# A change to a kernel

A Trainium2 kernel in raw Bass. Each change is traced through the code before it is run; then its result is given, and at the end why.

## The inputs

From the reference program:

~~~python
D_MODEL = 2048
BATCH = 1
SEQ = 256
DEPTH = 2
DEC_BATCH = 8
DEC_SEQ = 4
PAST_LEN = 1024
PAGE_SIZE = 128
D_A = D_MODEL // 2
A_GROUPS = 8
A_CHUNK = 128
B_HEADS = 8
B_HEAD_DIM = (D_MODEL // 2) // B_HEADS
D_B = B_HEADS * B_HEAD_DIM
MOBA_BLOCK = 256
MOBA_TOPK = 3
Q_BLOCK = 128
D_C = D_MODEL
CONV_W = 31
N_AB = (DEPTH + 1) // 2
N_CONV = DEPTH // 2
EPS = 1e-6
NEG = -1e30
kernel_name = 'hybrid_chunkmlp_moba_conformer_decode_step'
_drawn_inputs = setup_inputs
def setup_inputs(seed: int = 0) -> dict:
    key = jax.random.key(seed)
    ks = jax.random.split(key, 32)
    f = jnp.float32
    n_pages = PAST_LEN // PAGE_SIZE
    n_phys = (DEC_BATCH * n_pages * 5) // 4
    nrm = lambda k, s, sc: jax.random.normal(k, s, f) * sc
    d_ab_in = 3 * D_A + 4 * D_B
    perm = jax.random.permutation(ks[5], n_phys)[:DEC_BATCH * n_pages]
    return {
        'x_prompt': nrm(ks[0], (BATCH, SEQ, D_MODEL), 1.0),
        'x_sample': nrm(ks[1], (DEC_BATCH, DEC_SEQ, D_MODEL), 1.0),
        'cache_b_k': nrm(ks[2], (N_AB, n_phys, PAGE_SIZE, B_HEADS, B_HEAD_DIM), 1.0),
        'cache_b_v': nrm(ks[3], (N_AB, n_phys, PAGE_SIZE, B_HEADS, B_HEAD_DIM), 1.0),
        'state_c_conv': nrm(ks[4], (N_CONV, DEC_BATCH, CONV_W - 1, D_C), 0.5),
        'page_table': perm.reshape(DEC_BATCH, n_pages).astype(jnp.int32),
        'c_prompt': nrm(ks[6], (BATCH, D_MODEL), 1.0),
        'c_sample': nrm(ks[7], (DEC_BATCH, D_MODEL), 1.0),
        'ada_w': nrm(ks[8], (DEPTH, D_MODEL, 3 * D_MODEL), 0.5 * D_MODEL ** -0.5),
        'ada_b': nrm(ks[9], (DEPTH, 3 * D_MODEL), 0.01),
        'norm_g': 1.0 + nrm(ks[10], (DEPTH, D_MODEL), 0.05),
        'ab_w_in': nrm(ks[11], (N_AB, D_MODEL, d_ab_in), D_MODEL ** -0.5),
        'a_ln_g': 1.0 + nrm(ks[12], (N_AB, D_A), 0.05),
        'a_ln_b': nrm(ks[13], (N_AB, D_A), 0.05),
        'a_ws': nrm(ks[14], (N_AB, A_GROUPS, A_CHUNK, A_CHUNK), A_CHUNK ** -0.5),
        'a_bs': 1.0 + nrm(ks[15], (N_AB, A_GROUPS, A_CHUNK), 0.1),
        'ab_w_out': nrm(ks[16], (N_AB, D_A + D_B, D_MODEL), (D_A + D_B) ** -0.5),
        'c_w_in': nrm(ks[17], (N_CONV, D_MODEL, 3 * D_C), D_MODEL ** -0.5),
        'c_conv_w': nrm(ks[18], (N_CONV, CONV_W, D_C), CONV_W ** -0.5),
        'c_conv_b': nrm(ks[19], (N_CONV, D_C), 0.01),
        'c_ln_g': 1.0 + nrm(ks[20], (N_CONV, D_C), 0.05),
        'c_ln_b': nrm(ks[21], (N_CONV, D_C), 0.05),
        'c_w_out': nrm(ks[22], (N_CONV, D_C, D_MODEL), D_C ** -0.5),
        'final_norm_g': 1.0 + nrm(ks[23], (D_MODEL,), 0.05),
    }
def setup_inputs(seed=0):
    import zlib
    import numpy as np
    out = dict(_drawn_inputs(seed))
    spreads = {}
    factors = {'ada_b': 3.653, 'a_bs': 5.728, 'c_conv_b': 8.0, 'c_ln_g': 8.0, 'c_ln_b': 8.0}
    for name, (base, spread) in spreads.items():
        noise = np.random.default_rng([zlib.crc32(name.encode()), seed]).standard_normal(out[name].shape)
        drawn = base * np.exp(spread * noise) if base else spread * noise
        out[name] = __import__('jax').numpy.asarray(drawn.astype(out[name].dtype))
    for name, factor in factors.items():
        out[name] = (out[name] * factor).astype(out[name].dtype)
    return out
~~~

## The kernel

This version passes the check below. Parts that the changes do not touch are left out, as marked.

~~~python
from contextlib import ExitStack
import concourse.bass as bass
from concourse import mybir
F32 = mybir.dt.float32
F32R = mybir.dt.float32r
I32 = mybir.dt.int32
ACT = mybir.ActivationFunctionType
ALU = mybir.AluOpType
AX = mybir.AxisListType
P = 128
D = 2048
KC = D // P
SEQ = 256
NS, DS = 8, 4
SR0 = SEQ
R = SEQ + NS * DS
HEADS, HD = 8, 128
# ... lines 18 to 23 left out
CW = 31
HALO = CW - 1
NC9 = 1 + NS
EPS = 1e-6
NEG = -1e30
QSCALE = HD ** -0.5
SLOPES = [2.0 ** (-8.0 * (h + 1) / HEADS) for h in range(HEADS)]
PAIRS_QKV, PAIRS_REST, PAIRS_OUT, PAIRS_AB, PAIRS_Z = 12, 16, 8, 16, 8
P_AB = PAIRS_QKV + PAIRS_REST + PAIRS_OUT
# ... lines 33 to 39 stand in the diff
def trunk(nc, x_prompt, x_sample, cache_k, cache_v, state_conv, page_table, c_prompt, c_sample, ada_w, ada_b,
          norm_g, ab_w_in, a_ln_g, a_ln_b, a_ws, a_bs, ab_w_out, c_w_in, c_conv_w, c_conv_b, c_ln_g, c_ln_b,
          c_w_out, final_norm_g, y_prompt, y_sample, k_prompt, v_prompt, k_sample, v_sample, a_v_sample,
          conv_prompt, conv_sample):
    ada_v = ada_w.rearrange("l (k p) n -> l p k n", p=P)
    win_v = ab_w_in[0].rearrange("(k p) n -> p k n", p=P)
# ... lines 46 to 50 left out
    xp_v = x_prompt[0]
    xs_v = x_sample.rearrange("s i d -> (s i) d")
# ... lines 53 to 59 left out
    with ExitStack() as ctx:
        def sb(name, shape, dt=F32):
            return ctx.enter_context(nc.sbuf_tensor(name, shape, dt))
        def sem(name):
            return ctx.enter_context(nc.semaphore(name))
        XT = sb("XT", [P, KC, R])
        HH = sb("HH", [P, KC, R], F32R)
        HL = sb("HL", [P, KC, R], F32R)
        NACT = 56 * R
        ACTS = sb("ACTS", [P, NACT])
        WRAW = sb("WRAW", [P, 4, 4, 256])
        WHI = sb("WHI", [P, 4, 4, 256], F32R)
        WLO = sb("WLO", [P, 4, 4, 256], F32R)
        XR = sb("XR", [P, 4, 2048])
        CT = sb("CT", [P, KC, 32])
        ADA = sb("ADA", [P, 48, NC9])
        VT = sb("VT", [P, 208])
        IDENT = sb("IDENT", [P, P])
        ONES = sb("ONES", [P, P])
        SCR = sb("SCR", [P, 3 * R])
        CWT = sb("CWT", [P, KC, CW])
        RT = sb("RT", [P, 4])
        PS = ctx.enter_context(nc.psum_tensor("PS", [P, 8, 512], F32))
        ACC = [0, 1, 2, 3]
# ... lines 84 to 90 stand in the diff
        V_ALNG, V_ALNB = VT[:, 32:40], VT[:, 40:48]
        V_CB, V_CLNG, V_CLNB = VT[:, 48:64], VT[:, 64:80], VT[:, 80:96]
        V_FIN = VT[:, 96:112]
        V_ADAB = VT[:, 112:208]
        def A(lo, n, parts=P):
            return ACTS[0:parts, lo:lo + n]
        def chunks(first, n):
            return A(first * R, n * R).rearrange("p (c r) -> p c r", r=R)
        Q, K, V = chunks(0, 8), chunks(8, 8), chunks(16, 8)
        U, VA = chunks(32, 8), chunks(40, 8)
        KSM = A(15744, 160)
# ... lines 102 to 106 left out
        QROW, SLROW, SLOFF = KSM[:, 90:91], KSM[:, 91:92], KSM[:, 92:96]
        OMASK = KSM[:, 96:160].rearrange("p (b n) -> p b n", b=2)
# ... lines 109 to 117 stand in the diff
        ROWSEED = A(13824, P)
# ... lines 119 to 142 left out
        GP = SEQ + HALO + NS * EXPOS
        GLU = A(0, KC * GP).rearrange("p (c n) -> p c n", n=GP)
        Y = HF
        STROW = [GLU[0:120, :, HALO + P * t:HALO + P * t + P] for t in range(2)]
        EX = A(HOFF + KC * R, EXPOS * TAPROWS).rearrange("p (o l) -> p o l", l=TAPROWS)
# ... lines 148 to 154 stand in the diff
        s_setup_pe = sem("setup_transposed")
        s_setup_cp = sem("setup_copied")
        s_silu, s_crow = sem("cond_silu"), sem("cond_loaded")
# ... lines 158 to 164 left out
            "final_by_dve", "y_stored"))
# ... lines 166 to 175 stand in the diff
        s_act, s_dve, s_pool = sem("act_chain"), sem("dve_chain"), sem("pool_chain")
        s_stat, s_root = sem("statistic_ready"), sem("root_ready")
        s_rowt, s_rowc, s_rowc2 = sem("kv_rows_turned"), sem("kv_rows_copied"), sem("kv_rows_out")
        s_qs = sem("q_scaled")
# ... lines 180 to 203 left out
        xt_tr, xt_cp, acc_part = sem("x_turned"), sem("x_copied"), sem("partial_sums_taken")
        x_sq, x_diag, x_rb, s_sc = sem("x_row_squares"), sem("x_factors_spread"), sem("x_factors_summed"), sem("scale_ready")
        s_cw, s_cwt = sem("conv_weights_loaded"), sem("conv_weights_turned")
        s_xn = sem("x_times_factor")
# ... lines 208 to 215 left out
        def link(eng, who, ins):
            chain_n[who] += 1
            ins.then_inc(chain_sem[who], 1)
            eng.wait_ge(chain_sem[who], chain_n[who])
        def bc(ap, shape):
            return ap.to_broadcast(shape)
        def part(ap):
            return ap.rearrange("p c (s i) -> p c s i", i=DS)
        def store(eng, dst, src):
# ... lines 225 to 232 stand in the diff
                return win_v, 4 * (i % 4), 256 * col
# ... lines 234 to 243 stand in the diff
                act.wait_ge(w_used, i - 3)
            act.activation(WHI[:, i % 4], WRAW[:, i % 4], ACT.Copy).then_inc(w_hi, 1)
        def lo(eng, i):
            c = i % 4
            eng.wait_ge(w_hi, i + 1)
            eng.tensor_tensor(WLO[:, c], WRAW[:, c], WHI[:, c].bitcast(F32), ALU.subtract).then_inc(w_lo[c], 1)
        def product(pe, i, kk, n, k, banks, start, stop, read=None):
            c, out = i % 4, PS[:, banks[n], 0:R]
            whi, wlo = WHI[:, c, kk, n * P:(n + 1) * P], WLO[:, c, kk, n * P:(n + 1) * P]
            first = pe.matmul(out, whi, HH[:, k, :], start=start, stop=False)
            if read is not None:
                first.then_inc(read, 1)
            pe.matmul(out, whi, HL[:, k, :], start=False, stop=False)
            return pe.matmul(out, wlo, HH[:, k, :], start=False, stop=stop)
# ... lines 258 to 264 stand in the diff
                pe.wait_ge(w_lo[i % 4], i // 4 + 1)
            last = product(pe, i, kk, g % 2, 4 * c + kk, bank_pair(job), c == 0 and kk == 0, c == 3 and kk == 3, read)
            if g == 7:
                last.then_inc(w_used, 1)
        def rest_chunk(pe, n):
            for g in range(8):
                rest_part(pe, n, g)
# ... lines 272 to 278 stand in the diff
                pe.wait_ge(s_hl, KC + k + 1)
                for n in range(2):
                    last = product(pe, i, kk, n, k, bank_pair(q), h == 0 and kk == 0, h == 1 and kk == 3)
            last.then_inc(w_used, 1)
            if block is not None:
                ada_sum(pe, 16 + block, block, M1)
        def load_pair(sp, p, w_v, col):
            for c in range(4):
                sp.wait_ge(w_lo[c], p)
                sp.dma_start(WRAW[:, c], w_v[:, 4 * c:4 * c + 4, col:col + 256]).then_inc(w_raw[c], 16)
# ... lines 289 to 294 left out
        def products(pe, p, parity, inputs, turn=None):
            pe.wait_ge(acc_free, JO + p - 1)
            for c in range(4):
# ... lines 298 to 303 left out
                last.then_inc(w_used, 1)
                if c == 1 and turn is not None:
                    final_turn(pe, turn)
        def need(x, c):
            return 32 * min(x, 16) + 64 * max(0, min(x, 32) - 16) + 32 * max(0, x - 32)
# ... lines 309 to 315 stand in the diff
                             ada_v[layer, :, k:k + 2, col:col + 512]).then_inc(x_rdy[c], 16)
        def load_ada4(sp, x, a):
            for c in range(4):
                load_ada(sp, x, a, c)
        def ada_quarter(pe, x, a, bank, c):
            if a and c == 0:
                pe.wait_ge(ada_done, a)
            pe.wait_ge(x_rdy[c], need(x + 1, c))
            for kk in range(4):
                src = XR[:, c, kk * 512:(kk + 1) * 512].rearrange("p (m j b) -> p j m b", m=4, j=4)
                for j in range(4):
                    dst = PS[32 * j:32 * j + 32, bank, 0:P].rearrange("p (m b) -> p m b", m=4)
                    last = pe.matmul(dst, CT[:, 4 * c + kk, :], src[:, j],
                                     start=c == 0 and kk == 0, stop=c == 3 and kk == 3)
            last.then_inc(x_used[c], 1)
        def ada_sum(pe, x, a, bank, between=None):
            for c in range(4):
                ada_quarter(pe, x, a, bank, c)
# ... lines 334 to 376 stand in the diff
            link(dve, "dve", dve.tensor_tensor(sc, sc, bc(V_NORM[:, 16 * layer:16 * layer + 16].unsqueeze(2), [P, 16, NC9]), ALU.mult))
        def add_gated(dve, used, parity, n, seq):
            dve.wait_ge(w_used, used)
# ... lines 380 to 390 left out
            dve.tensor_tensor(xs, acc, xs, ALU.add).then_inc(s_res, 1)
            dve.wait_ge(s_res, seq + 1)
            dve.sem_inc(acc_free, 1)
        def root(act, n):
            act.wait_ge(s_stat, n)
            act.activation(RB, RB, ACT.Sqrt).then_inc(s_root, 1)
        def lo_part(dve, src, k, dst, count):
# ... lines 398 to 409 stand in the diff
                            (a_ln_b.rearrange("l (k p) -> (l k) p", p=P), 8),
                            (c_conv_b.rearrange("l (k p) -> (l k) p", p=P), 16),
# ... lines 412 to 441 stand in the diff
                pe.wait_ge(xt_cp, k - 3)
            for t, rows in ((0, P), (1, P), (2, NS * DS)):
# ... lines 444 to 522 stand in the diff
                link(dve, "dve", dve.tensor_scalar(OTMP[:, b, :], IOTA4, QROW, None, ALU.is_le))
            link(dve, "dve", dve.tensor_tensor(OTMP, OTMP, OMASK, ALU.mult))
            link(dve, "dve", dve.tensor_scalar(OTMP, OTMP, -NEG, NEG, ALU.mult, ALU.add))
            for n in range(NBLK):
                dve.tensor_scalar(SLOFF[:, n:n + 1], SLROW, float(BLOCK * n), None, ALU.mult)
# ... lines 528 to 551 stand in the diff
            pool.affine_select(out=IDENT[:], in_=IDENT[:], compare_op=ALU.not_equal, fill=1.0, base=0,
                               pattern=[[-1, P]], channel_multiplier=1).then_inc(s_ident, 1)
            pool.memset(ONES[:], 1.0).then_inc(s_ident, 1)
            pool.memset(RT[:, 3:4], EPS)
            pool.memset(RT[:, 0:3], 1.0).then_inc(s_ident, 1)
# ... lines 557 to 569 left out
                    last = pool.memset(OMASK[32 * j:32 * j + 32, b, DS * s:DS * s + DS], 1.0)
# ... lines 571 to 576 stand in the diff
                                         allow_small_or_imprecise_dtypes=True))
            pool.affine_select(out=PMASK[:, 0:P], in_=PMASK[:, 0:P], compare_op=ALU.is_ge, fill=-1e33, base=0,
                               pattern=[[-1, P]], channel_multiplier=1)
# ... lines 580 to 653 stand in the diff
# ... lines 654 to 656 left out
        def row_fill(pe, f):
            t, rt, half = FILLS[f]
            rows = P if rt < 2 else NS * DS
# ... lines 660 to 715 left out
        def prompt_out(pe, g):
# ... lines 717 to 724 left out
            pe.matmul(PS[:, M3, P:2 * P], v0, pt[:, P:2 * P], start=True, stop=False)
# ... lines 726 to 740 stand in the diff
            pe.wait_ge(ada_done, 12)
# ... lines 742 to 801 left out
        def prompt_take(dve, g):
            dve.wait_ge(s_po, g + 1)
            dve.tensor_copy(Q[:, g, 0:SEQ], PS[:, M3, 0:SEQ]).then_inc(s_pf, 1)
        def prompt_dve(dve):
            row_copy(dve, 7).then_inc(s_rowc2, 1)
# ... lines 807 to 816 stand in the diff
# ... lines 817 to 899 left out
        def k_pe(pe):
# ... lines 901 to 930 left out
# ... lines 931 to 937 stand in the diff
            act.wait_ge(zt_rdy, x + 1)
            act.sem_inc(acc_free, 1)
# ... lines 940 to 960 left out
        def row_exp(act, b):
            act.wait_ge(s_max, b + 1)
            act.activation(SROW, SROW, ACT.Exp, bias=NMAX, accum_out=ZSUM).then_inc(s_exp, 1)
        def k_act(act):
            act.wait_ge(s_kv, 16 * 5)
            act.wait_ge(s_po, HEADS)
            for u in range(8):
                for c in range(4):
                    k_save(act, u, c, 0)
                    if c % 2 == 0:
                        hi(act, 67 + 2 * u + c // 2)
# ... lines 972 to 978 stand in the diff
# ... lines 979 to 1163 left out
                    last.then_inc(g_vt, 1)
# ... lines 1165 to 1171 stand in the diff
            act.wait_ge(w_used, 109 + k // 4)
            act.wait_ge(zt_use, 5 + k // 2)
            act.activation(HH[:, k, :], VA[:, k, :], ACT.Copy).then_inc(s_hh, 1)
# ... lines 1175 to 1212 left out
        def mix_samples(dve):
# ... lines 1214 to 1216 left out
            for s in range(DS):
# ... lines 1218 to 1222 left out
                if s:
                    link(dve, "dve", dve.tensor_tensor(MIXS[:, :, :, s:], MIXS[:, :, :, s:], MIXT[:, :, :, s:], ALU.add))
# ... lines 1225 to 1231 stand in the diff
            va = VA[:, 2 * x:2 * x + 2, :]
# ... lines 1233 to 1433 left out
        def norm1_act(act):
# ... lines 1435 to 1446 left out
            act.wait_ge(w_used, 4 * P_AB)
            for k in range(KC):
                if k == 2:
                    state_copy(act, 5)
                if k == 4:
                    hi(act, 4 * P_AB + 2)
                    state_copy(act, 6)
# ... lines 1454 to 1460 stand in the diff
            dve.wait_ge(s_root, 3)
            dve.reciprocal(rb, RB).then_inc(s_stat, 1)
            dve.wait_ge(s_stat, 3)
            def samples(q):
                hs = HF[:, 4 * q:4 * q + 4, SR0:R]
# ... lines 1466 to 1792 left out
        def out1_dve(dve):
# ... lines 1794 to 1817 left out
            dst, src, rows, rt = row_view(9)
            dve.tensor_scalar(dst, src, RT[:, 0:1], None, ALU.mult).then_inc(f_end0, 1)
            dve.tensor_scalar(YROW[2][:, 0:1536], YROW[2][:, 0:1536], RT[0:NS * DS, 2:3], None, ALU.mult)
            dst, src, rows, rt = row_view(11)
            dve.tensor_scalar(dst, src, RT[0:rows, 2:3], None, ALU.mult).then_inc(f_end0, 1)
        def out1_pool(pool):
# ... lines 1824 to 1827 left out
            for s in range(NS):
# ... lines 1829 to 1844 stand in the diff
# ... lines 1845 to 1976 left out
~~~

## The check

Each version is built for the chip and then run in the instruction-level simulator with its race detector on. The run must end, and the outputs must be finite and agree with the reference within bounds. A version can fail by a data race, a semaphore race, a deadlock, NaN or inf, wrong values, a read of memory that it has not written, or a refusal by the build. The simulator fills memory that was never written with NaN and refuses most reads of bytes that still belong to an earlier tile. The race detector takes semaphore waits and drains, with what follows from them, as order. Queue order serves between TensorE's matmuls and transposes, except in the row-tile case below; on another engine it does not order a compute instruction's write after an earlier compute instruction's read, whatever the distance. It also counts as data races, when nothing orders them, two engines on one PSUM bank and 32-partition quadrant, reads included; two matmuls from different row tiles of one tiling mode into one bank and quadrant; and two Pool instructions in which different Q7 cores both read or both write the same 16 partitions, the cores being counted from each operand's start partition. A wait on an engine's compute instruction covers its earlier compute instructions. Most reads of SBUF or PSUM bytes last written under another tensor's name are refused, padding included.

## Change 1, to the kernel above

~~~diff
--- before.py
+++ after.py
@@ -33,7 +33,9 @@
 P_Z = P_AB + PAIRS_AB
 P_OUT1 = P_Z + PAIRS_Z
 NQKV = 4 * PAIRS_QKV
-JO = NQKV + 16 + 16 - P_AB
+NPART = 2 * NQKV
+JO = NPART + 16 + 16 - P_AB
+QKV_ORDER = (4, 5, 6, 7, 0, 1, 2, 3, 8, 9, 10, 11)
 X_AB, A_AB = 36, 20
 TAPROWS = 72
 EXPOS = HALO + DS
@@ -84,7 +86,6 @@
         M0, M1, M2, M3 = 4, 5, 6, 7
         RB = SCR[:, 0:R]
         SQ = [SCR[:, R:2 * R], SCR[:, 2 * R:3 * R]]
-        ADAS = SCR[:, R:R + 512]
         ADAT = SCR[:, R:R + P]
         RZ = RT[:, 0:2]
         V_NORM = VT[:, 0:32]
@@ -109,9 +110,9 @@
         PST = A(15904, 16)
         PTAB = A(16064, 64, 1).bitcast(I32)
         XROW = [A(0, D), A(2048, D), A(4096, D, 32)]
-        CROW = A(6144, D, 32)
+        CONDS, CONDP = A(7424, P), A(7552, P, KC)
         VROWS1, VROWS2 = A(8192, P, 112), A(8320, P, 96)
-        CWROW = A(4608, CW * P, KC)
+        CWROW = A(6912, 512, 124).rearrange("p (t c) -> p t c", t=4)
         HOFF = KC * (SEQ + HALO + NS * EXPOS)
         HF = A(HOFF, KC * R).rearrange("p (c r) -> p c r", r=R)
         DIAG = A(13536, R)
@@ -148,7 +149,7 @@
         Z = XR[:].rearrange("p a n -> p (a n)")[:, 0:KC * R].rearrange("p (c r) -> p c r", r=R)
         YROW = [A(HOFF, D), A(HOFF + D, D), A(HOFF + 2 * D, D, 32)]
         s_rows = [sem(f"rows_loaded{t}") for t in range(3)]
-        s_cz = sem("crow_zeroed")
+        s_cz = sem("cond_zeroed")
         s_vec = sem("vectors_loaded")
         s_ptab = sem("page_table_loaded")
         s_ident = sem("identity_built")
@@ -166,10 +167,10 @@
         w_raw = [sem(f"w_raw{c}") for c in range(4)]
         w_lo = [sem(f"w_lo{c}") for c in range(4)]
         w_hi, w_used = sem("w_hi"), sem("w_used")
-        acc_free = sem("acc_free")
+        acc_free, s_half = sem("acc_free"), sem("half_chunk_done")
         x_rdy = [sem(f"x_rdy{c}") for c in range(4)]
         x_used = [sem(f"x_used{c}") for c in range(4)]
-        ada_cp, ada_tr, ada_part, ada_done = sem("ada_copied"), sem("ada_turned"), sem("ada_reduced"), sem("ada_done")
+        ada_tr, ada_done = sem("ada_turned"), sem("ada_done")
         s_sq, s_sqmm, va_sum = sem("squares_ready"), sem("squares_summed"), sem("va_chunks_added")
         s_pen = sem("penalty_added")
         s_hf, s_hh, s_hl = sem("rows_normalised"), sem("input_hi"), sem("input_lo")
@@ -225,8 +226,6 @@
             eng.dma_start(dst, src).then_inc(s_out, 16)
             OUTS[0] += 1
         def w_src(i):
-            if i < 48:
-                return win_v, 4 * (i // 12), 256 * (12 + i % 12)
             if i < 112:
                 r = (i - 48) // 4
                 col = (4 + r, 24 + r - 4, r - 8, 8 + r - 12)[r // 4]
@@ -234,10 +233,17 @@
             x, h = (i - 112) // 2 % 8, (i - 112) % 2
             return wout_v, 8 * ((i - 112) // 16) + 4 * h, 256 * x
         def w_load(sp, i):
-            c, (view, k, col) = i % 4, w_src(i)
+            c = i % 4
             if i >= 4:
                 sp.wait_ge(w_lo[c], i // 4)
-            sp.dma_start(WRAW[:, c], view[:, k:k + 4, col:col + 256]).then_inc(w_raw[c], 16)
+            if i < NQKV:
+                k, col = 2 * (i // 6), 256 * (12 + QKV_ORDER[2 * (i % 6)])
+                sp.dma_start(halves(WRAW, c), win_v[:, k:k + 2, col:col + 512]).then_inc(w_raw[c], 16)
+            else:
+                view, k, col = w_src(i)
+                sp.dma_start(WRAW[:, c], view[:, k:k + 4, col:col + 256]).then_inc(w_raw[c], 16)
+        def halves(w, c):
+            return w[:, c].rearrange("p k n -> p (k n)").rearrange("p (k n) -> p k n", k=2)
         def hi(act, i):
             act.wait_ge(w_raw[i % 4], 16 * (i // 4) + 16)
             if i >= 4:
@@ -258,7 +264,7 @@
         def bank_pair(job):
             return ACC[0:2] if job % 2 == 0 else ACC[2:4]
         def rest_part(pe, n, g, read=None):
-            i, job, c, kk = 48 + n, 48 + n // 4, n % 4, g // 2
+            i, job, c, kk = 48 + n, NPART + n // 4, n % 4, g // 2
             if g == 0:
                 if c == 0:
                     pe.wait_ge(acc_free, job - 1)
@@ -272,7 +278,7 @@
         def out_chunk(pe, y, block=None):
             i, q, h = 112 + y, y // 2, y % 2
             if h == 0:
-                pe.wait_ge(acc_free, 64 + q - 1)
+                pe.wait_ge(acc_free, NPART + 16 + q - 1)
             pe.wait_ge(w_lo[i % 4], i // 4 + 1)
             for kk in range(4):
                 k = 8 * (q // 8) + 4 * h + kk
@@ -309,7 +315,13 @@
         def load_ada(sp, x, a, c):
             if x:
                 sp.wait_ge(x_used[c], x)
-            layer, col = (0, 512 * (a // 2 + 4 * (a % 2))) if a < 8 else (0, 512 * a) if a < 12 else (1, 512 * (a - 12))
+            if a < 8:
+                for part_of in range(2):
+                    col = D * part_of + 256 * a
+                    sp.dma_start(XR[:, c, :].rearrange("p (k n) -> p k n", k=4)[:, :, 256 * part_of:256 * part_of + 256],
+                                 ada_v[0, :, 4 * c:4 * c + 4, col:col + 256]).then_inc(x_rdy[c], 16)
+                return
+            layer, col = (0, 512 * a) if a < 12 else (1, 512 * (a - 12))
             for half in range(2):
                 k = 4 * c + 2 * half
                 sp.dma_start(XR[:, c, half * 1024:(half + 1) * 1024].rearrange("p (k n) -> p k n", k=2),
@@ -334,43 +346,19 @@
                 if between is not None:
                     between(c)
         def ada_home(dve, x, a, bank):
-            b, layer = (a // 2 + 4 * (a % 2), 0) if a < 8 else (a, 0) if a < 12 else (a - 12, 1)
             dve.wait_ge(x_used[3], x + 1)
             dve.transpose(ADAT, PS[:, bank, 0:P]).then_inc(ada_tr, 1)
             dve.wait_ge(ada_tr, a + 1)
+            if a < 8:
+                dst, bias = (t.rearrange("p (t c) r -> p t c r", t=2)[:, :, 2 * a:2 * a + 2] for t in
+                             (ADA[:, 0:32, :], bc(V_ADAB[:, 0:32].unsqueeze(2), [P, 32, NC9])))
+                src = ADAT.rearrange("p (t c r) -> p t c r", t=2, c=2)[:, :, :, 0:NC9]
+                dve.tensor_tensor(dst, src, bias, ALU.add).then_inc(ada_done, 1)
+                return
+            b, layer = (a, 0) if a < 12 else (a - 12, 1)
             bias = V_ADAB[:, 48 * layer + 4 * b:48 * layer + 4 * b + 4]
             dve.tensor_tensor(ADA[:, 4 * b:4 * b + 4, :], ADAT.rearrange("p (m r) -> p m r", m=4)[:, :, 0:NC9],
                               bc(bias.unsqueeze(2), [P, 4, NC9]), ALU.add).then_inc(ada_done, 1)
-        def first_sum(pe, x, a, bank, between=None):
-            if a:
-                pe.wait_ge(ada_done, a)
-            for c in range(4):
-                pe.wait_ge(x_rdy[c], need(x + 1, c))
-                for kk in range(4):
-                    last = pe.matmul(PS[32 * kk:32 * kk + 32, bank, :], CT[:, 4 * c + kk, :],
-                                     XR[:, c, kk * 512:(kk + 1) * 512], start=c == 0, stop=c == 3)
-                last.then_inc(x_used[c], 1)
-                if between is not None:
-                    between(c)
-        def first_copy(act, x, a, bank):
-            act.wait_ge(x_used[3], x + 1)
-            if a:
-                act.wait_ge(ada_tr, a)
-            act.activation(ADAS, PS[:, bank, :], ACT.Copy).then_inc(ada_cp, 1)
-        def first_turn(pe, a):
-            pe.wait_ge(ada_cp, a + 1)
-            for m in range(4):
-                last = pe.transpose(PS[:, M1, m * P:(m + 1) * P], ADAS[:, m * P:(m + 1) * P], IDENT[:])
-            last.then_inc(ada_tr, 1)
-        def first_home(dve, a):
-            b = 4 * a
-            dve.wait_ge(ada_tr, a + 1)
-            dst = ADA[:, 4 * b:4 * b + 4, :]
-            src = PS[:, M1, :].rearrange("p (m j r) -> p m r j", m=4, j=4)[:, :, 0:NC9, :]
-            dve.tensor_reduce(dst, src, AX.X, ALU.add).then_inc(ada_part, 1)
-            dve.wait_ge(ada_part, a + 1)
-            bias = V_ADAB[:, 4 * b:4 * b + 4]
-            dve.tensor_tensor(dst, dst, bc(bias.unsqueeze(2), [P, 4, NC9]), ALU.add).then_inc(ada_done, 1)
         def scale_times_gain(dve, layer):
             sc = ADA[:, 16:32, :]
             link(dve, "dve", dve.tensor_scalar(sc, sc, 1.0, None, ALU.add))
@@ -398,12 +386,25 @@
             dve.wait_ge(s_hh, count + 1)
             dve.tensor_tensor(HL[:, dst, :], src[:, k, :], HH[:, dst, :].bitcast(F32), ALU.subtract).then_inc(s_hl, 1)
         def start_act(act):
-            act.wait_ge(s_cz, 1)
-            act.dma_start(CROW[0:1, :], c_prompt).then_inc(s_crow, 16)
-            act.dma_start(CROW[1:NC9, :], c_sample).then_inc(s_crow, 16)
-            act.dma_start(XROW[0], xp_v[0:P]).then_inc(s_rows[0], 16)
-            act.dma_start(XROW[1], xp_v[P:2 * P]).then_inc(s_rows[1], 16)
-            act.dma_start(XROW[2], xs_v).then_inc(s_rows[2], 16)
+            act.dma_start(CONDS, c_sample.rearrange("s (k p) -> (s k) p", p=P)).then_inc(s_crow, 16)
+            act.dma_start(CONDP, c_prompt.rearrange("s (k p) -> (s k) p", p=P)).then_inc(s_crow, 16)
+            act.wait_ge(s_ident, 2)
+            act.activation(SCR[:, 0:1], ONES[:, 0:1], ACT.Silu)
+            act.wait_ge(s_crow, 32)
+            act.activation(CONDS, CONDS, ACT.Silu)
+            act.activation(CONDP, CONDP, ACT.Silu).then_inc(s_silu, 1)
+            act.wait_ge(s_ident, 3)
+            for t, rows in ((0, P), (1, P), (2, NS * DS)):
+                act.wait_ge(s_rows[t], 16)
+                if t == 2:
+                    act.wait_ge(x_sq, 1)
+                act.activation(XSQ[t], XROW[t], ACT.Square, accum_out=RT[0:rows, t:t + 1]).then_inc(x_sq, 1)
+            hi(act, 0)
+            act.wait_ge(s_stat, 1)
+            act.activation(RT[:, 0:3], RT[:, 0:3], ACT.Sqrt).then_inc(s_root, 1)
+            modulate(act, 0)
+            hi(act, 1)
+        def small_loads(sp):
             at = 0
             for t, rows in ((norm_g.rearrange("l (k p) -> (l k) p", p=P), 32),
                             (a_ln_g.rearrange("l (k p) -> (l k) p", p=P), 8),
@@ -412,30 +413,12 @@
                             (c_ln_g.rearrange("l (k p) -> (l k) p", p=P), 16),
                             (c_ln_b.rearrange("l (k p) -> (l k) p", p=P), 16),
                             (final_norm_g.rearrange("(k p) -> k p", p=P), 16)):
-                act.dma_start(VROWS1[at:at + rows, :], t).then_inc(s_vec, 16)
+                sp.dma_start(VROWS1[at:at + rows, :], t).then_inc(s_vec, 16)
                 at += rows
-            act.dma_start(VROWS2, ada_b.rearrange("l (k p) -> (l k) p", p=P)).then_inc(s_vec, 16)
-            act.dma_start(PTAB, page_table.rearrange("(a s) t -> a (s t)", a=1)).then_inc(s_ptab, 16)
-            act.wait_ge(s_crow, 32)
-            act.activation(CROW, CROW, ACT.Silu).then_inc(s_silu, 1)
-            act.wait_ge(s_ident, 3)
-            for t, rows in ((0, P), (1, P), (2, NS * DS)):
-                act.wait_ge(s_rows[t], 16)
-                if t == 2:
-                    act.wait_ge(x_sq, 1)
-                act.activation(XSQ[t], XROW[t], ACT.Square, accum_out=RT[0:rows, t:t + 1]).then_inc(x_sq, 1)
-            act.wait_ge(s_stat, 1)
-            act.activation(RT[:, 0:3], RT[:, 0:3], ACT.Sqrt).then_inc(s_root, 1)
-            first_copy(act, 0, 0, M0)
-            hi(act, 0)
-            act.wait_ge(xt_tr, KC)
-            act.wait_ge(s_setup_pe, 2)
-            act.dma_start(CWROW.rearrange("k (w p) -> k w p", p=P),
-                          c_conv_w[0].rearrange("w (k p) -> k w p", p=P)).then_inc(s_cw, 16)
-            first_copy(act, 1, 1, M0)
-            modulate4(act, 0)
-            for i in range(1, 4):
-                hi(act, i)
+            sp.dma_start(VROWS2, ada_b.rearrange("l (k p) -> (l k) p", p=P)).then_inc(s_vec, 16)
+            sp.dma_start(CWROW, c_conv_w[0].rearrange("w (k p) -> (w k) p", p=P).rearrange("(t r) p -> r t p", t=4)
+                         ).then_inc(s_cw, 16)
+            sp.dma_start(PTAB, page_table.rearrange("(a s) t -> a (s t)", a=1)).then_inc(s_ptab, 16)
         XSQ = [A(HOFF, D), A(HOFF + D, D), A(HOFF, D, NS * DS)]
         def x_turn(pe, k):
             if k >= 4:
@@ -444,79 +427,90 @@
                 last = pe.transpose(PS[:, ACC[k % 4], t * P:t * P + rows], XROW[t][:, k * P:(k + 1) * P],
                                     IDENT[0:rows, 0:rows])
             last.then_inc(xt_tr, 1)
+        def keep_warm(pe, bank, count):
+            for _ in range(count):
+                pe.matmul(PS[:, bank, 0:P], ONES[:], ONES[:], start=True, stop=True)
         def start_pe(pe):
-            pe.wait_ge(s_ident, 3)
+            pe.wait_ge(s_ident, 2)
+            keep_warm(pe, M1, 12)
             pe.wait_ge(s_silu, 1)
-            for k in range(KC):
-                last = pe.transpose(PS[:, M3, k * 32:(k + 1) * 32], CROW[:, k * P:(k + 1) * P], IDENT[0:32, 0:32])
-            last.then_inc(s_setup_pe, 1)
+            pe.transpose(PS[:, M3, 0:P], CONDS, IDENT[:])
+            pe.transpose(PS[:, M3, P:P + KC], CONDP, IDENT[0:KC, 0:KC]).then_inc(s_setup_pe, 1)
+            keep_warm(pe, M1, 16)
+            for t in range(3):
+                pe.wait_ge(s_rows[t], 16)
+            for k in range(8):
+                x_turn(pe, k)
             pe.wait_ge(s_setup_cp, 1)
-            def between(c):
-                if c == 2:
-                    for t in range(3):
-                        pe.wait_ge(s_rows[t], 16)
-                    for k in range(4):
-                        x_turn(pe, k)
-            first_sum(pe, 0, 0, M0, between)
-            for k in range(4, 8):
+            ada_quarter(pe, 0, 0, M0, 0)
+            for k in range(8, 13):
+                x_turn(pe, k)
+            ada_quarter(pe, 0, 0, M0, 1)
+            for k in range(13, KC):
                 x_turn(pe, k)
             pe.wait_ge(s_vec, 8 * 16)
             pe.transpose(PS[:, M2, 0:112], VROWS1, IDENT[0:112, 0:112])
             pe.transpose(PS[:, M2, 112:208], VROWS2, IDENT[0:96, 0:96]).then_inc(s_setup_pe, 1)
-            for k in range(8, KC):
-                x_turn(pe, k)
-            first_turn(pe, 0)
             pe.wait_ge(s_consts, 1)
-            pe.wait_ge(s_setup_cp, 2)
-            pe.transpose(PS[:, M2, 0:P], ROWSEED, IDENT[:]).then_inc(s_setup_pe, 1)
+            pe.transpose(PS[:, M2, 256:384], ROWSEED, IDENT[:]).then_inc(s_setup_pe, 1)
             pe.wait_ge(x_diag, 1)
             for t, rows in ((0, P), (1, P), (2, NS * DS)):
                 last = pe.matmul(PS[:, M3, t * P:t * P + rows], ONES[0:rows, :], DIAG[0:rows, t * P:t * P + rows],
                                  start=True, stop=True)
             last.then_inc(x_rb, 1)
-            first_sum(pe, 1, 1, M0)
-            first_turn(pe, 1)
+            ada_quarter(pe, 0, 0, M0, 2)
+            pe.wait_ge(s_cw, 16)
+            for t in range(4):
+                last = pe.transpose(PS[:, M1, 124 * t:124 * t + 124], CWROW[:, t, :], IDENT[0:124, 0:124])
+            last.then_inc(s_cwt, 1)
+            ada_quarter(pe, 0, 0, M0, 3)
+            pe.wait_ge(xt_cp, KC)
+            keep_warm(pe, ACC[3], 24)
         def x_copy(dve, k):
             dve.wait_ge(xt_tr, k + 1)
             dve.tensor_copy(XT[:, k, :], PS[:, ACC[k % 4], 0:R]).then_inc(xt_cp, 1)
-        def x_scaled(dve, kg):
-            ks = slice(4 * kg, 4 * kg + 4)
-            dve.tensor_tensor(HF[:, ks, :], XT[:, ks, :], bc(RB.unsqueeze(1), [P, 4, R]), ALU.mult).then_inc(s_xn, 1)
+        def x_scaled(dve, k, n):
+            ks = slice(k, k + n)
+            dve.tensor_tensor(HF[:, ks, :], XT[:, ks, :], bc(RB.unsqueeze(1), [P, n, R]), ALU.mult).then_inc(s_xn, n)
         def start_dve(dve):
-            dve.memset(CROW, 0.0).then_inc(s_cz, 1)
+            dve.memset(CT[:], 0.0).then_inc(s_cz, 1)
             dve.wait_ge(s_setup_pe, 1)
-            dve.tensor_copy(CT[:], PS[:, M3, :].rearrange("p (k c) -> p k c", c=32)).then_inc(s_setup_cp, 1)
-            for k in range(8):
+            dve.wait_ge(s_cz, 1)
+            dve.tensor_copy(CT[:, :, 1:NC9], PS[:, M3, 0:P].rearrange("p (s k) -> p k s", k=KC))
+            dve.tensor_copy(CT[:, :, 0:1], PS[:, M3, P:P + KC].unsqueeze(2)).then_inc(s_setup_cp, 1)
+            for k in range(12):
                 x_copy(dve, k)
-            dve.wait_ge(s_setup_pe, 2)
-            dve.tensor_copy(VT[:], PS[:, M2, 0:208]).then_inc(s_setup_cp, 1)
             dve.wait_ge(x_sq, 3)
             link(dve, "dve", dve.tensor_scalar(RT[:, 0:3], RT[:, 0:3], 1.0 / D, EPS, ALU.mult, ALU.add))
             dve.reciprocal(RT[:, 0:3], RT[:, 0:3]).then_inc(s_stat, 1)
-            for k in range(8, KC):
+            for k in range(12, KC):
                 x_copy(dve, k)
             dve.wait_ge(s_root, 1)
             for t, rows in ((0, P), (1, P), (2, NS * DS)):
                 last = dve.tensor_scalar(DIAG[0:rows, t * P:t * P + rows], IDENT[0:rows, 0:rows], RT[0:rows, t:t + 1], None,
                                          ALU.mult)
             last.then_inc(x_diag, 1)
-            first_home(dve, 0)
             dve.wait_ge(s_setup_pe, 3)
-            dve.tensor_copy(QROW, PS[:, M2, 0:1])
-            link(dve, "dve", dve.tensor_copy(SLROW, PS[:, M2, 32:33]))
+            link(dve, "dve", dve.tensor_copy(VT[:], PS[:, M2, 0:208]))
+            sb1 = V_ADAB[:, 16:32]
+            dve.tensor_scalar(sb1, sb1, 1.0, None, ALU.add).then_inc(s_setup_cp, 1)
             dve.wait_ge(x_rb, 1)
             link(dve, "dve", dve.tensor_copy(RB, PS[:, M3, 0:R]))
             dve.wait_ge(xt_cp, KC)
-            x_scaled(dve, 0)
-            first_home(dve, 1)
-            scale4(dve, 0)
-            for k in range(4):
+            x_scaled(dve, 0, 2)
+            dve.tensor_copy(QROW, PS[:, M2, 256:257])
+            link(dve, "dve", dve.tensor_copy(SLROW, PS[:, M2, 288:289]))
+            dve.wait_ge(s_cwt, 1)
+            dve.tensor_copy(CWT[:], PS[:, M1, 0:KC * CW].rearrange("p (w k) -> p k w", k=KC)).then_inc(s_setup_cp, 1)
+            dve.wait_ge(s_setup_cp, 3)
+            ada_home(dve, 0, 0, M0)
+            scale(dve, 0)
+            lows(dve, 0)
+            lo(dve, 1)
+            x_scaled(dve, 2, 2)
+        def lows(dve, a):
+            for k in (2 * a, 2 * a + 1):
                 lo_part(dve, HF, k, k, k)
-            for i in range(1, 4):
-                lo(dve, i)
-            for kg in range(1, 4):
-                x_scaled(dve, kg)
-            own_mask(dve)
         def own_mask(dve):
             dve.wait_ge(s_consts, 2)
             for b in range(2):
@@ -528,24 +522,23 @@
             for b in range(2):
                 last = dve.scalar_tensor_tensor(OMASK[:, b, :], IOTA4, SLROW, OTMP[:, b, :], ALU.mult, ALU.add)
             last.then_inc(s_setup_cp, 1)
-        def scale4(dve, kg):
-            ks = slice(4 * kg, 4 * kg + 4)
-            sc = ADA[:, 16 + 4 * kg:20 + 4 * kg, :]
-            dve.wait_ge(ada_done, 2 * kg + 2)
-            link(dve, "dve", dve.tensor_scalar(sc, sc, 1.0, None, ALU.add))
-            dve.tensor_tensor(sc, sc, bc(V_NORM[:, ks].unsqueeze(2), [P, 4, NC9]), ALU.mult).then_inc(s_sc, 1)
-            dve.wait_ge(s_sc, kg + 1)
-            dve.wait_ge(s_xn, kg + 1)
+        def scale(dve, a):
+            ks = slice(2 * a, 2 * a + 2)
+            sc = ADA[:, 16 + 2 * a:18 + 2 * a, :]
+            dve.wait_ge(ada_done, a + 1)
+            dve.tensor_tensor(sc, sc, bc(V_NORM[:, ks].unsqueeze(2), [P, 2, NC9]), ALU.mult).then_inc(s_sc, 1)
+            dve.wait_ge(s_sc, a + 1)
+            dve.wait_ge(s_xn, 2 * a + 2)
             hs = part(HF[:, ks, SR0:R])
-            link(dve, "dve", dve.tensor_tensor(hs, hs, bc(sc[:, :, 1:NC9].unsqueeze(3), [P, 4, NS, DS]), ALU.mult))
-            dve.tensor_tensor(hs, hs, bc(ADA[:, ks, 1:NC9].unsqueeze(3), [P, 4, NS, DS]), ALU.add).then_inc(s_hf, 1)
-        def modulate4(act, kg):
-            act.wait_ge(s_sc, kg + 1)
-            act.wait_ge(s_xn, kg + 1)
-            for k in range(4 * kg, 4 * kg + 4):
+            link(dve, "dve", dve.tensor_tensor(hs, hs, bc(sc[:, :, 1:NC9].unsqueeze(3), [P, 2, NS, DS]), ALU.mult))
+            dve.tensor_tensor(hs, hs, bc(ADA[:, ks, 1:NC9].unsqueeze(3), [P, 2, NS, DS]), ALU.add).then_inc(s_hf, 1)
+        def modulate(act, a):
+            act.wait_ge(s_sc, a + 1)
+            act.wait_ge(s_xn, 2 * a + 2)
+            for k in (2 * a, 2 * a + 1):
                 link(act, "act", act.activation(HF[:, k, 0:SEQ], HF[:, k, 0:SEQ], ACT.Identity,
                                                 bias=ADA[:, k, 0:1], scale=ADA[:, 16 + k, 0:1]))
-                act.wait_ge(s_hf, kg + 1)
+                act.wait_ge(s_hf, a + 1)
                 act.activation(HH[:, k, :], HF[:, k, :], ACT.Copy).then_inc(s_hh, 1)
         def start_pool(pool):
             link(pool, "pool", pool.memset(IDENT[:], 0.0))
@@ -571,6 +564,8 @@
             link(pool, "pool", last)
             pool.sem_inc(s_consts, 1)
             lo(pool, 0)
+            for i in range(6, NQKV):
+                lo(pool, i)
             pool.wait_ge(s_hl, KC)
             pool.iota(PMASK[:, 0:P], [[1, P]], base=0, channel_multiplier=-1, allow_small_or_imprecise_dtypes=True)
             link(pool, "pool", pool.iota(PMASK[:, P:384], [[1, 2 * P]], base=-P, channel_multiplier=-1,
@@ -580,74 +575,89 @@
             pool.affine_select(out=PMASK[:, P:384], in_=PMASK[:, P:384], compare_op=ALU.is_ge, fill=-1e33, base=P,
                                pattern=[[-1, 2 * P]], channel_multiplier=1).then_inc(s_pm, 1)
         PART_SETS = [ACC[0:2], ACC[2:4], [M2, M3]]
-        SUM_AT = {3: 2, 8: 3, 13: 4, 19: 5, 25: 6, 31: 7, 37: 8, 41: 9, 45: 10}
-        def part_set(i):
-            return PART_SETS[i % 3 if i < NQKV - PAIRS_QKV else i % 2]
+        SUM_AT = {4: 1, 9: 2, 14: 3, 19: 4, 24: 5, 29: 6, 34: 7, 38: 8, 42: 9, 46: 10}
+        SINGLE = NPART - PAIRS_QKV
+        def part_set(q):
+            return PART_SETS[q % 3 if q < SINGLE else q % 2]
         def part_products(pe, i):
-            kg, j = i // PAIRS_QKV, i % PAIRS_QKV
-            if i >= 3:
-                pe.wait_ge(acc_free, i - 2 if i < NQKV - PAIRS_QKV + 2 else i - 1)
-            pe.wait_ge(w_lo[i % 4], i // 4 + 1)
-            for kk in range(4):
-                if j == 0:
-                    pe.wait_ge(s_hl, 4 * kg + kk + 1)
-                for n in range(2):
-                    last = product(pe, i, kk, n, 4 * kg + kk, part_set(i), kk == 0, kk == 3)
-            last.then_inc(w_used, 1)
+            g, c = i // 6, i % 4
+            whi, wlo = halves(WHI, c), halves(WLO, c)
+            pe.wait_ge(w_lo[c], i // 4 + 1)
+            for pair in range(2):
+                q = 2 * i + pair
+                if q >= 3:
+                    pe.wait_ge(acc_free, q - 2 if q < SINGLE + 2 else q - 1)
+                for kk in range(2):
+                    k = 2 * g + kk
+                    if i % 6 == 0:
+                        pe.wait_ge(s_hl, k + 1)
+                    for n in range(2):
+                        out = PS[:, part_set(q)[n], 0:R]
+                        at = slice((2 * pair + n) * P, (2 * pair + n + 1) * P)
+                        pe.matmul(out, whi[:, kk, at], HH[:, k, :], start=kk == 0, stop=False)
+                        pe.matmul(out, whi[:, kk, at], HL[:, k, :], start=False, stop=False)
+                        last = pe.matmul(out, wlo[:, kk, at], HH[:, k, :], start=False, stop=kk == 1)
+                last.then_inc((s_half, w_used)[pair], 1)
             if i in SUM_AT:
                 ada_sum(pe, SUM_AT[i], SUM_AT[i], M0)
-        def part_out(dve, i):
-            kg, j = i // PAIRS_QKV, i % PAIRS_QKV
-            dve.wait_ge(w_used, i + 1)
-            dst = A(2 * j * R, 2 * R).rearrange("p (c r) -> p c r", r=R)
-            src = PS[:, part_set(i)[0]:part_set(i)[0] + 2, 0:R]
-            if kg == 0:
-                dve.tensor_copy(dst, src).then_inc(acc_free, 1)
-            else:
-                if j < 2:
-                    dve.wait_ge(acc_free, PAIRS_QKV * kg)
-                dve.tensor_tensor(dst, src, dst, ALU.add).then_inc(acc_free, 1)
+        def part_view(q):
+            j = QKV_ORDER[q % PAIRS_QKV]
+            return (A(2 * j * R, 2 * R).rearrange("p (c r) -> p c r", r=R),
+                    PS[:, part_set(q)[0]:part_set(q)[0] + 2, 0:R])
+        def part_first(act, q):
+            act.wait_ge((s_half, w_used)[q % 2], q // 2 + 1)
+            dst, src = part_view(q)
+            act.activation(dst, src, ACT.Copy).then_inc(acc_free, 1)
+        def part_add(dve, q):
+            dve.wait_ge((s_half, w_used)[q % 2], q // 2 + 1)
+            if q % PAIRS_QKV == 0:
+                dve.wait_ge(acc_free, q)
+            dst, src = part_view(q)
+            dve.tensor_tensor(dst, src, dst, ALU.add).then_inc(acc_free, 1)
         def qkv_pe(pe):
             for i in range(NQKV):
                 part_products(pe, i)
-                if i == 4:
-                    pe.wait_ge(s_cw, 16)
-                    pe.wait_ge(acc_free, 3)
-                    for w in range(CW):
-                        last = pe.transpose(PS[:, M3, w * KC:(w + 1) * KC], CWROW[:, w * P:(w + 1) * P], IDENT[0:KC, 0:KC])
-                    last.then_inc(s_cwt, 1)
-                    pe.wait_ge(s_setup_cp, 4)
                 if i >= 45:
-                    pe.wait_ge(acc_free, 44)
+                    pe.wait_ge(acc_free, SINGLE + 4)
                     row_fill(pe, 2 * (i - 45))
                     row_fill(pe, 2 * (i - 45) + 1)
         def qkv_act(act):
             for i in range(NQKV):
-                hi(act, i + 4)
-                if i in (8, 20, 32):
-                    modulate4(act, i // PAIRS_QKV + 1)
+                if i < 6:
+                    part_first(act, 2 * i)
+                    hi(act, i + 2)
+                    part_first(act, 2 * i + 1)
+                if i >= 5:
+                    for n in {5: (8,), 6: (9, 10), 7: (11,)}.get(i, (i + 4,)):
+                        hi(act, n)
+                if i in SUM_AT and SUM_AT[i] < 8:
+                    modulate(act, SUM_AT[i])
                 if i >= 45:
                     row_copy(act, 2 * (i - 45)).then_inc(s_rowc, 1)
         def qkv_dve(dve):
             for i in range(NQKV):
-                kg, j = i // PAIRS_QKV, i % PAIRS_QKV
-                part_out(dve, i)
-                lo(dve, i + 4)
-                if i == 3:
-                    dve.wait_ge(s_cwt, 1)
-                    dve.tensor_copy(CWT[:], PS[:, M3, 0:KC * CW].rearrange("p (w k) -> p k w", k=KC)).then_inc(s_setup_cp, 1)
-                if i == 8 or i - 1 in SUM_AT and i != 9:
-                    a = SUM_AT[i if i == 8 else i - 1]
+                if i < 4:
+                    lo(dve, i + 2)
+                    if i < 3:
+                        x_scaled(dve, 4 * i + 4, 4)
+                    else:
+                        own_mask(dve)
+                if i >= 6:
+                    part_add(dve, 2 * i)
+                    part_add(dve, 2 * i + 1)
+                if i >= 44:
+                    lo(dve, i + 4)
+                if i in SUM_AT:
+                    a = SUM_AT[i]
                     ada_home(dve, a, a, M0)
-                    if i in (8, 20, 32):
-                        scale4(dve, kg + 1)
-                if kg < 3 and 9 <= j <= 10:
-                    for k in (4 * kg + 2 * j - 14, 4 * kg + 2 * j - 13):
-                        lo_part(dve, HF, k, k, k)
-                if 40 <= i < 44:
-                    q = Q[:, 2 * (i - 40):2 * (i - 40) + 2, :]
-                    dve.wait_ge(acc_free, i - 3)
-                    dve.tensor_scalar(q, q, QSCALE, None, ALU.mult).then_inc(s_qs, 1)
+                    if a < 8:
+                        scale(dve, a)
+                        lows(dve, a)
+                if i == 46:
+                    dve.wait_ge(acc_free, SINGLE + 8)
+                    for j in range(4):
+                        q = Q[:, 2 * j:2 * j + 2, :]
+                        dve.tensor_scalar(q, q, QSCALE, None, ALU.mult).then_inc(s_qs, 1)
                 if i >= 45:
                     row_copy(dve, 2 * (i - 45) + 1).then_inc(s_rowc2, 1)
         FILLS = [(K, 2, 0), (K, 2, 1), (K, 0, 0), (K, 0, 1), (K, 1, 0), (K, 1, 1),
@@ -726,15 +736,15 @@
             pe.matmul(PS[:, M3, P:2 * P], v1, pt[:, 2 * P:384], start=False, stop=True).then_inc(s_po, 1)
         def prompt_pe(pe):
             rest_chunk(pe, 0)
-            pe.wait_ge(acc_free, 46)
+            pe.wait_ge(acc_free, NPART - 2)
             row_fill(pe, 6)
             row_fill(pe, 7)
             rest_chunk(pe, 1)
             row_fill(pe, 8)
-            pe.wait_ge(acc_free, 48)
+            pe.wait_ge(acc_free, NPART)
             row_fill(pe, 9)
+            rest_chunk(pe, 2)
             ada_sum(pe, 11, 11, M1)
-            rest_chunk(pe, 2)
             row_fill(pe, 10)
             row_fill(pe, 11)
             rest_chunk(pe, 3)
@@ -807,10 +817,10 @@
             lo(dve, 52)
             row_copy(dve, 9).then_inc(s_rowc2, 1)
             lo(dve, 53)
-            ada_home(dve, 11, 11, M1)
             row_copy(dve, 11).then_inc(s_rowc2, 1)
             link(dve, "dve", dve.memset(QM, 0.0))
             mask_q(dve, 1)
+            ada_home(dve, 11, 11, M1)
             lo(dve, 54)
             va_out(dve, 0)
             dve.wait_ge(s_pm, 1)
@@ -931,7 +941,7 @@
             k_scores(pe, 7, 3)
         def silu_zt(act, job, x):
             act.wait_ge(w_used, 48 + 4 * (job - 47))
-            act.wait_ge(acc_free, job)
+            act.wait_ge(acc_free, NQKV + job)
             if x:
                 act.wait_ge(zt_use, x)
             act.activation(ZT, PS[:, bank_pair(job)[0]:bank_pair(job)[0] + 2, 0:R], ACT.Silu).then_inc(zt_rdy, 1)
@@ -972,7 +982,7 @@
                     k_save(act, u, c, 2)
                     if u < 2 and c % 2:
                         x = 2 * u + c // 2
-                        act.wait_ge(acc_free, 49 + x)
+                        act.wait_ge(acc_free, NPART + 1 + x)
                         act.activation(VA[:, 2 * x:2 * x + 2, :], VA[:, 2 * x:2 * x + 2, :], ACT.Gelu_apprx_tanh).then_inc(g_act, 1)
                     if u in (2, 4, 6) and c == 0:
                         silu_zt(act, 51 + u // 2, u // 2 - 1)
@@ -1165,7 +1175,7 @@
         def gelu_u(act, x):
             job = 56 + x
             act.wait_ge(w_used, 48 + 4 * (job - 47))
-            act.wait_ge(acc_free, job)
+            act.wait_ge(acc_free, NQKV + job)
             act.activation(U[:, 2 * x:2 * x + 2, :], PS[:, bank_pair(job)[0]:bank_pair(job)[0] + 2, 0:R],
                            ACT.Gelu_apprx_tanh).then_inc(acc_free, 1)
         def ya_hi(act, k):
@@ -1225,7 +1235,7 @@
             link(dve, "dve", dve.tensor_tensor(vs, MIXS, bc(BSB[:, :, 0:DS].unsqueeze(2), [P, GC, NS, DS]), ALU.add))
         def times_u(dve, x):
             va = VA[:, 2 * x:2 * x + 2, :]
-            dve.wait_ge(acc_free, 57 + x)
+            dve.wait_ge(acc_free, NPART + 9 + x)
             dve.wait_ge(g_mr, 4)
             link(dve, "dve", dve.tensor_tensor(va, va, U[:, 2 * x:2 * x + 2, :], ALU.mult))
         def times_za(dve, x):
@@ -1454,7 +1464,7 @@
                     state_copy(act, 7)
                 if k == 8:
                     hi(act, 4 * P_AB + 3)
-                act.wait_ge(s_hf, 4 + (k + 1 if k < 4 else k // 4 + 4))
+                act.wait_ge(s_hf, 8 + (k + 1 if k < 4 else k // 4 + 4))
                 act.activation(HH[:, k, :], HF[:, k, :], ACT.Identity, bias=ADA[:, k, 0:1]).then_inc(s_hh, 1)
         def norm1_dve(dve):
             rb = PS[:, M2, 0:R]
@@ -1829,16 +1839,25 @@
                 store(pool, conv_sample[0, s, HALO - DS:HALO, :], CPROW[HALO + DS * s:HALO + DS * s + DS])
         @block.sync
         def _(sp):
+            sp.dma_start(XROW[0], xp_v[0:P]).then_inc(s_rows[0], 16)
+            sp.dma_start(XROW[1], xp_v[P:2 * P]).then_inc(s_rows[1], 16)
+            sp.dma_start(XROW[2], xs_v).then_inc(s_rows[2], 16)
+            small_loads(sp)
+            w_load(sp, 0)
             load_ada4(sp, 0, 0)
-            w_load(sp, 0)
-            load_ada4(sp, 1, 1)
-            i = 1
-            for a, upto in ((2, 5), (3, 11), (4, 16), (5, 21), (6, 27), (7, 33), (8, 39), (9, 45), (10, 49), (11, 53),
+            w_load(sp, 1)
+            w_load(sp, 2)
+            i = 3
+            for a, upto in ((1, 3), (2, 9), (3, 14), (4, 19), (5, 24), (6, 29), (7, 34), (8, 39), (9, 43), (10, 47), (11, 51),
                             (12, 57), (13, 60), (14, 63), (15, 66)):
                 while i < upto:
                     w_load(sp, i)
                     i += 1
-                load_ada4(sp, a, a)
+                for c in range(4):
+                    load_ada(sp, a, a, c)
+                    if a < 11 and c < 3:
+                        w_load(sp, i)
+                        i += 1
             for i in range(66, 69):
                 w_load(sp, i)
             sp.wait_ge(s_ptab, 16)
~~~

### Trace

1. Hunks in order.
- Constants: `NPART = 96`, `JO` from 44 to 92, `QKV_ORDER`.
- Scratch: `ADAS` goes; CONDS is 7424..7552, CONDP 7552..7680, CWROW 6912..7424 of ACTS.
- Semaphores: `s_half` added; `ada_cp`, `ada_part` removed.
- `w_load`/`halves`: QKV chunks become two k-rows by 512 columns. `rest_part`, `out_chunk`: acc_free offsets.
- `load_ada`, `ada_home`: a<8 holds two shift and two scale chunks; `first_*` removed.
- `start_act`, `small_loads`, `start_pe`, `start_dve`: the start is rebuilt in banks M0..M3 and ACC.
- `scale`, `modulate`, `lows`: eight steps of two chunks; s_sc, s_xn, s_hf.
- Pool takes lo 6..47. `part_*`, `qkv_*`: 96 half parts, the first 12 evacuated by ACT.
- Late waits shifted; the ada 11 sum and home moved; the sync load order rewritten.

2. Does the new start storage collide? Q, K, V fill 24*288 = 6912 elements; XROW ends at 6144. CWROW begins at 6912, CONDS at 7424, VROWS1 at 8192, HF/XSQ at HOFF = 16*558 = 8928. All disjoint except XROW under Q..V. ACT's `part_first` overwrites XROW after PE's `s_half`, which follows all x_turns. ACT's own Square reads precede `x_sq` 3, which DVE awaits before `s_stat` 1, which ACT awaits. That WAR has a semaphore path.

3. Conditioning. CONDS is (s k) by p, 128x128; its transpose gives column s*16+k, and `"p (s k) -> p k s"` fills CT columns 1..8. CONDP fills column 0. CT is zeroed first with `dve.wait_ge(s_cz, 1)`. s_silu covers both Silus. ONES for the warm matmuls is ready at s_ident 2. The dummy Silu writes SCR[:,0] (RB); RB's later DVE write follows through s_silu, PE and x_rb. Closed.

4. Start banks. M3: CT's copies precede x_diag, which PE awaits before the x_rb matmuls. M2: the VT copy awaits `s_setup_pe` 3, after the ROWSEED transpose to 256:384; QROW and SLROW read 256 and 288. M1: warm matmuls, then four 124-column transposes, 496 columns; column t*124+r equals w*16+k, as the CWT copy expects. ACC: `pe.wait_ge(xt_cp, KC)` precedes the last warm matmuls. Could q=2 overwrite M2/M3 while DVE reads? Chunk 0 awaits `s_hl`, incremented after DVE's QROW, RB and CWT copies. Closed.

5. Start deadlock? PE turns 0..7 after s_setup_pe 1; DVE copies CT, then x_copy 0..11. Turn 15 awaits xt_cp 12, available. DVE then awaits x_sq 3, from ACT, which needs only DMAs, s_ident and XSQ reuse. x_copy 12..15 follow turns that do not depend on s_root. x_diag, x_rb, s_cwt and ada_home 0 each follow an instruction already reachable. `hi(act, 0)` needs w_raw[0], loaded without a wait.

6. Ada layout. For a<8 each k row in XR is 256 shift columns then 256 scale columns. The 32x32 transposes put channel m*128+p at ADAT[p, m, r]; m=0,1 land in ADA 2a, 2a+1 and m=2,3 in 16+2a, 17+2a. Each operand has three free dims. Is the +1 lost? `dve.tensor_scalar(sb1, sb1, 1.0, ...)` puts it in the bias after a linked VT copy, and ada_home 0 awaits s_setup_cp 3 (CT, VT, CWT). Layer 1 biases start at 48, untouched. x_rdy gains two DMAs of 16, matching `need`'s 32. ADAT reuse: x_used for a+1 follows PE's ada_done wait, so the earlier read is over.

7. s_xn grows 2, 4, 8, 12, 16; scale and modulate need 2a+2: 2, 4, 6, ..., 16. Every wait is met by one determined increment from DVE. The instruction `then_inc(s_xn, n)` has n = 2 or 4. The Trainium skill's overview says compute semaphores increment by 1; whether the builder refuses a larger amount is not shown by any printed line. This stays as a doubt.

8. Weight arithmetic. Chunk i loads k = 2*(i//6) and 512 columns at 256*(12+QKV_ORDER[2*(i%6)]); order pairs (4,5), (6,7), (0,1), ... are adjacent. q=2i+pair gives q%12 = 2*(i%6)+pair, and columns (2*pair+n)*128 match chunk 2j+n. Each part starts at kk=0 and stops on wlo at kk=1. Sound.

9. Bank reuse. q uses set q%3 below 84, waiting q-2, so q-3 is out. q=84 takes set 0, last held by 81: 82 awaited. q=85: set 1, held by 82: 83 awaited. q=86: set 0, held by 84: 85 awaited. Good.

10. acc_free is incremented by ACT (q 0..11) and DVE (q≥12): can a wait be met by either? DVE's q=12 first awaits 12, so counts stay in order. The same wait covers ACT's writes read by q=12..23; q=24 awaits 24 for DVE's own sums.

11. hi order on ACT: 0, 1, then 2..7 in i=0..5, 8 at i=5, 9 and 10 at 6, 11 at 7, i+4 onward, ending at 51: once each. lo: pool 0, DVE 1..5, pool 6..47, DVE 48..51. For slot 0, lo 4 on DVE and lo 8 on Pool share w_lo[0]; hi(8) awaits w_used 5, so chunk 4 has passed its w_lo wait. No semaphore race. Pool's operands are SBUF only.

12. First trips. Chunk 0 needs lo 0 and s_hl 1, 2; part_first 0, hi 2, lo 2 follow. At i=4 PE runs ada_sum 1; ACT has issued hi 6 before modulate 1; DVE has issued lo 4 and 5. Chunk 6 needs s_hl 3, 4 from lows 1 and acc_free 10, 11. Chunk 12 needs a=2, summed after chunk 9. Middle: a=4 after 19, needed at 24. Last: a=7 after 34, needed at 42.

13. Loader. w0, ada 0, w1, w2; then ada 1 quarters with w3, w4, w5. w5 awaits lo 1, which DVE issues after lows 0, independent of ada 1. Next w6..8, ada 2 (x_used 2, after chunk 4) with w9..11. w11 awaits lo 7; hi 7 at ACT i=5 needs chunk 5's first half, already fed. Ada 10 goes with w47..49 after w46; w49 awaits lo 45, whose hi is at i=41. w50, then ada 11 after sum 10 at chunk 46. w51..56 precede ada 12, which awaits sum 11 after chunk 50. No cycle.

14. Tail. The final group puts K in q=84..87, so `SINGLE + 4` = 88 covers the K row fills; Q is q=88..91 and `SINGLE + 8` = 92 guards scaling; V ends at 96. Earlier fixed waits rise by 48, as do `silu_zt`, gelu, `times_u` and JO; parity of `bank_pair` is kept as 96 is even. s_hf grows from 4 to 8 and norm1 uses 8.

15. ada_home 11 now follows mask_q 1; `pe.wait_ge(ada_done, 12)` remains before later work. row_fill's banks and any left-out s_setup_cp wait (CWT and own_mask exchange places 3 and 4) are in left-out lines. DVE and Pool dependants of own_mask run far later.

16. No printed line leads to a fault. The riskiest new access is ACT's overwriting of XROW by `part_first`, closed by s_half together with x_sq and s_stat; the remaining risk is the increment above 1 and the omitted lines. A pass is the forecast.

Verdict before the run: it passes the check (chance of passing: 77 in 100).

### Result

The version passed the check. It also gave the right result on a Trainium2 chip.

## Why change 1 passed

A near version failed with a data race:

~~~text
PsumBankConflict: PSUM bank conflict (core 0): DVE READ(PS) and the earlier PE WRITE(PS) both use PSUM bank 6, partitions 0-31, and nothing orders them: the earlier instruction is PE instruction #113 and engine DVE is only synchronized with PE instructions through #112.
Prior Instruction I-3535 :  PE Matmult wait:S[k_constants]>=1 out=[dt.float32@PS_set+3328:[[4096, 128], [1, 128]]] in=[dt.float32@IDENT_set:[[128, 128], [1, 128]], dt.float32@ACTS_set+13824:[[16128, 128], [1, 128]]] start_tensor_calc=True stop_tensor_calc=True is_transpose=True tile_size=(128, 128) tile_position=(0, 0)  update:S[setup_transposed]++1
[cut]
~~~

From that version to this one:

~~~diff
--- before.py
+++ after.py
@@ -491,5 +491,5 @@
                                          ALU.mult)
             last.then_inc(x_diag, 1)
-            dve.wait_ge(s_setup_pe, 2)
+            dve.wait_ge(s_setup_pe, 3)
             link(dve, "dve", dve.tensor_copy(VT[:], PS[:, M2, 0:208]))
             sb1 = V_ADAB[:, 16:32]
@@ -499,5 +499,4 @@
             dve.wait_ge(xt_cp, KC)
             x_scaled(dve, 0, 2)
-            dve.wait_ge(s_setup_pe, 3)
             dve.tensor_copy(QROW, PS[:, M2, 256:257])
             link(dve, "dve", dve.tensor_copy(SLROW, PS[:, M2, 288:289]))
@@ -629,9 +628,7 @@
                     hi(act, i + 2)
                     part_first(act, 2 * i + 1)
-                if 5 <= i < 8:
-                    hi(act, 2 * i - 2)
-                    hi(act, 2 * i - 1)
-                elif i >= 8:
-                    hi(act, i + 4)
+                if i >= 5:
+                    for n in {5: (8,), 6: (9, 10), 7: (11,)}.get(i, (i + 4,)):
+                        hi(act, n)
                 if i in SUM_AT and SUM_AT[i] < 8:
                     modulate(act, SUM_AT[i])
@@ -1468,5 +1465,5 @@
                 if k == 8:
                     hi(act, 4 * P_AB + 3)
-                act.wait_ge(s_hf, 4 + (k + 1 if k < 4 else k // 4 + 4))
+                act.wait_ge(s_hf, 8 + (k + 1 if k < 4 else k // 4 + 4))
                 act.activation(HH[:, k, :], HF[:, k, :], ACT.Identity, bias=ADA[:, k, 0:1]).then_inc(s_hh, 1)
         def norm1_dve(dve):
~~~

The tightest place is the start-up in bank `M2`, bank 6. PE puts three transposes there: `VROWS1` at 0:112, `VROWS2` at 112:208 (`s_setup_pe` 2) and `ROWSEED` at 256:384 (`s_setup_pe` 3). DVE copies columns 0:208 into `VT`. The columns do not overlap, but the check counts two engines on one bank and quadrant as a race, and the Trainium skill's PSUM page says that disjoint columns of one bank and quadrant still collide.

The near version waited only for 2 before that copy, so the third transpose was unordered with it. Its message fits: 3328 = 6 × 512 + 256 is the start of `M2`'s 256:384, the input is `ACTS_set+13824` (`ROWSEED`), and DVE was ordered through PE #112, not #113. The message does not name the DVE operands, but the `VT` copy is the only printed DVE read of `M2` between the near version's waits for 2 and for 3.

Here `dve.wait_ge(s_setup_pe, 3)` stands before the `VT` copy and covers the later `QROW` and `SLROW` reads. PE's next printed write to `M2` is part 2, in chunk 1. Chunk 0 first awaits `s_hl`, which DVE increments after those reads.

The trace in hindsight. The forecast was right. Step 4 decided it: "the VT copy awaits `s_setup_pe` 3, after the ROWSEED transpose". Step 14's "Earlier fixed waits rise by 48" is too wide: the K row-fill wait went from `pe.wait_ge(acc_free, 44)` to `SINGLE + 4` = 88, a rise of 44; the step gives 88 itself. The other recounted numbers hold.

Step 7's doubt is settled for this kernel: `then_inc(s_xn, n)` with n of 2 or 4 built and gave the right result on the chip. That disagrees with the skill overview's words that compute semaphores increment by 1. Step 15 left the row-fill banks and unseen `s_setup_cp` waits to omitted lines; the run found no fault there.

To carry over. When transposes are packed into one PSUM bank and quadrant under a counting semaphore, check that the first reader on another engine waits for the last of them, even when its columns were finished earlier, or that PE waits for that reader before the later ones.
